# A change to a kernel

A Trainium2 kernel in Tile. Each change is traced through the code before it is run; then its result is given, and at the end why.

## The inputs

From the reference program:

~~~python
D_MODEL = 1024
BATCH = 1
SEQ = 1024
DEPTH = 1
DEC_BATCH = 8
DEC_SEQ = 16
PAST_LEN = 128
CHUNK = 64
LEFT_CHUNKS = 8
ATTN_REACH = LEFT_CHUNKS * CHUNK
N_HEADS_A = 8
HEAD_DIM_A = 64
D_A = N_HEADS_A * HEAD_DIM_A
REL_CLIP = 128
N_REL = 2 * REL_CLIP + 1
MLP_CHUNK = 128
N_GROUPS_B = 4
D_B = 512
GROUP_DIM_B = D_B // N_GROUPS_B
D_FF = ((8 * D_MODEL // 3 + 255) // 256) * 256
CONV_W = 3
N_BRANCH = 2
D_IN = 3 * D_A + 2 * D_B + N_BRANCH * D_MODEL
EPS = 1e-6
kernel_name = 'streaming_band_attn_spatial_gating_convffn'
_first_inputs = setup_inputs
_narrow_inputs = setup_inputs
~~~

The reference program's inputs, by name, type and shape:

~~~text
x_prompt: float32 [1, 1024, 1024]
x_sample: float32 [8, 16, 1024]
cache_attn_k: float32 [1, 8, 128, 8, 64]
cache_attn_v: float32 [1, 8, 128, 8, 64]
cache_ffn_conv: float32 [1, 8, 2, 2816]
c_prompt: float32 [1, 1024]
c_sample: float32 [8, 1024]
norm1_g: float32 [1, 1024]
norm2_g: float32 [1, 1024]
w_ada: float32 [1, 1024, 6144]
b_ada: float32 [1, 6144]
w_in: float32 [1, 1024, 4608]
q_norm_g: float32 [1, 64]
k_norm_g: float32 [1, 64]
rel_bias: float32 [1, 8, 257]
v_norm_g: float32 [1, 512]
w_spatial: float32 [1, 4, 128, 128]
b_spatial: float32 [1, 4, 128]
w_out_a: float32 [1, 512, 1024]
w_out_b: float32 [1, 512, 1024]
w_out: float32 [1, 1024, 1024]
w_ffn_in: float32 [1, 1024, 5632]
ffn_conv_w: float32 [1, 3, 2816]
ffn_conv_b: float32 [1, 2816]
w_ffn_out: float32 [1, 2816, 1024]
~~~

## The kernel

This version passes the check below. Parts that the changes do not touch are left out, as marked.

~~~python
from contextlib import ExitStack
from itertools import zip_longest
import concourse.bass as bass
import concourse.tile as tile
from concourse import mybir
from concourse._compat import with_exitstack
from concourse.masks import make_identity
F32 = mybir.dt.float32
F32R = mybir.dt.float32r
AF = mybir.ActivationFunctionType
ALU = mybir.AluOpType
AX = mybir.AxisListType
P = 128
D = 1024
KD = D // P
SEQ = 1024
NTP = SEQ // P
NT = NTP + 1
TOK = NT * P
CH = 384
NC = TOK // CH
QB = TOK // 4
DB, DS = 8, 16
H, DH = 8, 64
DA = H * DH
NPAIR = H // 2
NREL = 257
BAND = 640
DFF = 2816
NF = DFF // P
EPS = 1e-6
NEG = -1.0e30
@with_exitstack
def tile_layer(ctx: ExitStack, tc: tile.TileContext, io):
    nc = tc.nc
    pe, act, dve, pool, sp = nc.tensor, nc.scalar, nc.vector, nc.gpsimd, nc.sync
    ctx_h = ExitStack()
    const = ctx.enter_context(tc.tile_pool(name="const", bufs=1))
    xp = ctx.enter_context(tc.tile_pool(name="xp", bufs=1))
    wp = ctx.enter_context(tc.tile_pool(name="wp", bufs=9))
    wst = ctx.enter_context(tc.tile_pool(name="wst", bufs=5))
    slot = ctx.enter_context(tc.tile_pool(name="slot", bufs=14))
    psums = ctx.enter_context(ExitStack())
    banks = {}
    def psum_phase(mm, tp, s):
        psums.close()
        pl = psums.enter_context(tc.tile_pool(name=f"psum{mm}{tp}{s}", bufs=1, space=bass.MemoryType.PSUM))
        banks.update(pool=pl, mm=mm, tp=tp, s=s)
    psum_phase(3, 3, 1)
    dram = ctx.enter_context(tc.tile_pool(name="dram", bufs=1, space=bass.MemoryType.DRAM))
    def dap(t, off, ap):
        return bass.AP(tensor=t.tensor, offset=t.offset + off, ap=ap)
    def stile(n, name, dt=F32):
        t = slot.tile([P, 1152], dt, tag="s", name=name)
        return t[:, :n]
    def mmps(name, n=512):
        return banks["pool"].tile([P, 512], F32, tag="mm", name=name, bufs=banks["mm"])[:, :n]
    def tpps(name, n=512):
        return banks["pool"].tile([P, 512], F32, tag="tp", name=name, bufs=banks["tp"])[:, :n]
    def sps2(name):
        return banks["pool"].tile([P, 2, 512], F32, tag="s", name=name, bufs=banks["s"])
    def split(hi, lo, src, eng=None):
        act.activation(hi, src, AF.Copy)
        (eng or dve).tensor_tensor(lo, src, hi.bitcast(F32), ALU.subtract)
    def load_w(src, shape, name, eng=None):
        n = 1
        for s in shape:
            n *= s
        st = wst.tile([P, 512], F32, tag="wst", name=f"{name}s")
        dst = st[:, :n]
        if len(shape) == 2:
            dst = dst.rearrange("p (a b) -> p a b", a=shape[0])
        if len(shape) == 3:
            dst = dst.rearrange("p (c a b) -> p c a b", c=shape[0], a=shape[1])
            for i in range(shape[0]):
                sp.dma_start(dst[:, i], src[:, i])
        else:
            sp.dma_start(dst, src)
        w = wp.tile([P, 2, 512], F32R, tag="w", name=name)
        split(w[:, 0, :n], w[:, 1, :n], st[:, :n], eng)
        return w
    def mm3(ps, pairs):
        n = len(pairs)
        for i, (ah, al, bh, bl) in enumerate(pairs):
            pe.matmul(ps, lhsT=ah, rhs=bh, start=(i == 0), stop=False)
            pe.matmul(ps, lhsT=ah, rhs=bl, start=False, stop=False)
            pe.matmul(ps, lhsT=al, rhs=bh, start=False, stop=(i == n - 1))
    def mm_tok(ps, xT, w, t, n):
        c, o = divmod(t * P, CH)
        hi, lo = xT[0][c], xT[1][c]
        mm3(ps, [(hi[:, k, o:o + P], lo[:, k, o:o + P], w[k][:, 0, :n], w[k][:, 1, :n]) for k in range(len(w))])
    def mm_feat(ps, xT, w, o, c):
        hi, lo = xT[0][c], xT[1][c]
        mm3(ps, [(w[k][:, 0, o:o + P], w[k][:, 1, o:o + P], hi[:, k, :], lo[:, k, :]) for k in range(len(w))])
    def new_xT(name):
        return [[xp.tile([P, KD, CH], F32R, tag=f"x{a}{c}", name=f"{name}{a}{c}") for c in range(NC)] for a in range(2)]
    ident = const.tile([P, P], F32, name="ident")
    make_identity(nc, ident)
    mhalf = const.tile([P, 4], F32, name="mhalf")
    pool.memset(mhalf, -0.5)
    def rstd_of(ss, n, width, pl, name):
        r = pl.tile([P, n], F32, tag=f"rs{n}", name=name, bufs=3)
        pool.tensor_scalar(r, ss, 1.0 / width, EPS, ALU.mult, ALU.add)
        pool.tensor_tensor(r, r, mhalf[:, 0:n], ALU.pow)
        return r
    NPAR = 2 * KD + KD + KD + 4 * NF + 1
    parT = const.tile([P, P], F32, name="parT")
    G2 = const.tile([P, KD, 9], F32, name="G2")
    S2 = const.tile([P, KD, 9], F32, name="S2")
    ada_d = dram.tile([3, P, 512], F32, name="ada_d")
    mb_d = dram.tile([KD, P, TOK], F32, name="mb_d")
    ga_d = dram.tile([KD, P, TOK], F32, name="ga_d")
    x1_d = dram.tile([TOK, D], F32, name="x1_d")
    aT_d = [dram.tile([P, TOK], F32, name=f"aT_d{f}") for f in range(NF)]
    rel_d = dram.tile([H, 512], F32, name="rel_d")
    relx_d = dram.tile([H, P, 512], F32, name="relx_d")
    x_p = io["x_prompt"].rearrange("b s d -> (b s) d")
    x_s = io["x_sample"].rearrange("b s d -> (b s) d")
    def xrows(t):
        return x_p[t * P:(t + 1) * P, :] if t < NTP else x_s
    w_in = io["w_in"][0]
    w_ada = io["w_ada"][0]
    cond = ctx_h.enter_context(tc.tile_pool(name="cond", bufs=1))
    cT = cond.tile([P, KD, 32], F32, name="cT")
    bp = ctx_h.enter_context(tc.tile_pool(name="bp", bufs=1))
    G1 = bp.tile([P, KD, 9], F32, name="G1")
    S1 = bp.tile([P, KD, 9], F32, name="S1")
    craw = stile(D, "craw")
    parr = cond.tile([P, P], F32, name="parr")
# ... lines 130 to 132 left out
    def load_x(c):
        buf = xp.tile([P, 3, D], F32, tag=f"x{c}2", name=f"xin{c}") if c < 2 else None
        for t in range(3 * c, 3 * c + 3):
            xts[t] = stile(D, f"x{t}") if buf is None else buf[:, t - 3 * c, :]
            sp.dma_start(xts[t], xrows(t))
            little()
            yield
    small = []
    def little():
        if small:
            sp.dma_start(*small.pop(0))
    def feat_rows(t):
        return t.rearrange("o (f p) -> (o f) p", p=P)
# ... lines 146 to 148 left out
    for src, n in rowsrc:
# ... lines 150 to 153 left out
    def load_ada(q):
        for u in (0, 2, 1, 3):
            dst = stile(D, f"adaw0_{q}_{u}").rearrange("p (k n) -> p k n", k=4)
            c0 = (u // 2) * D + q * 256
            r0 = (u % 2) * 512
            sp.dma_start(dst, w_ada[r0:r0 + 512, c0:c0 + 256].rearrange("(k r) n -> r k n", k=4))
            little()
            ada_u[q, u] = dst
            yield
    def both(*gens):
        for _ in zip_longest(*gens):
            pass
    both(load_ada(0), load_x(0))
    def load_block(src, n0, n, name, nk=KD, eng=None):
        return [load_w(src[k * P:(k + 1) * P, n0:n0 + n], [n], f"{name}_{k}", eng) for k in range(nk)]
    def load_pairs(src, n0, name, nk=KD):
        w = []
        for k in range(0, nk, 2):
            t = load_w(src[k * P:(k + 2) * P, n0:n0 + 256].rearrange("(k r) n -> r k n", k=2), [2, 256], f"{name}_{k}")
            w += [t[:, :, 0:256], t[:, :, 256:512]]
        return w
# ... lines 175 to 177 left out
    ps = tpps("cps")
# ... lines 179 to 181 left out
    def normalise(xt, pl, jk, nm):
        ss = pl.tile([P, 1], F32, tag="ss", name=f"{nm}ss", bufs=4)
        act.activation(jk, xt, AF.Square, accum_out=ss)
        r = rstd_of(ss, 1, D, pl, f"{nm}r")
        dve.tensor_scalar(xt, xt, r, None, ALU.mult)
    def transpose_k(c, k, xs, nm):
        ps = tpps(f"{nm}ps{c}_{k}", CH)
        for i in range(3):
            pe.transpose(ps[:, i * P:(i + 1) * P], xs[i][:, k * P:(k + 1) * P], ident)
        return ps
    def modulate(xT, c, k, x, G, S, pl, nm, tag="modt", bufs=3):
        npr = CH if c < NC - 1 else CH - P
        t = pl.tile([P, CH], F32, tag=tag, name=f"{nm}t{c}_{k}", bufs=bufs)
        hi, lo = xT[0][c][:, k, :], xT[1][c][:, k, :]
# ... lines 196 to 221 left out
    def ada_T(sb, g):
        pst = tpps(f"adat{g}")
        for b in range(4):
            pe.transpose(pst[:, b * P:(b + 1) * P], sb[:, b * P:(b + 1) * P], ident)
        return pst.rearrange("p (b j r) -> p j b r", b=4, j=4)
    def bc9(v):
        return v.unsqueeze(2).to_broadcast([P, KD, 9])
    h1T = new_xT("h1T")
    wv = []
    NE = 5
    vbps = [mmps(f"vbps{t}") for t in range(3)]
    jps = sps2("jps").rearrange("p a b -> p (a b)")
    def mm_tok_k(ps, xT, w, t, k, n):
        c, o = divmod(t * P, CH)
        ah, al = xT[0][c][:, k, o:o + P], xT[1][c][:, k, o:o + P]
        pe.matmul(ps, lhsT=ah, rhs=w[:, 0, :n], start=(k == 0), stop=False)
        pe.matmul(ps, lhsT=ah, rhs=w[:, 1, :n], start=False, stop=False)
        pe.matmul(ps, lhsT=al, rhs=w[:, 0, :n], start=False, stop=(k == KD - 1))
    def vb_early(q, c):
        for k in (2 * q, 2 * q + 1):
            for t in range(3 * c, min(3 * c + 3, NE)):
                mm_tok_k(vbps[t], h1T, wv[k], t, k, 512)
    def load_wv(q):
        for k in (2 * q, 2 * q + 1):
            wv.append(load_w(w_in[k * P:(k + 1) * P, 2048:2560], [512], f"wv_{k}", pool))
    def ada_mm(q):
        ps = tpps(f"adaps0_{q}", P)
        for k in range(KD):
            for j in range(4):
                pe.matmul(ps[32 * j:32 * j + 32, :], lhsT=cT[:, k, :], rhs=ada_u[q, 2 * (j // 2) + k // 4][:, k % 4, (j % 2) * P:(j % 2 + 1) * P], start=(k == 0), stop=(k == KD - 1))
        return ps
    def shift_scale(q, ps):
        sb = bp.tile([P, P], F32, tag="adasb", name=f"adasb0_{q}", bufs=2)
        dve.tensor_copy(sb, ps)
        pst = tpps(f"adat0_{q}", P)
        pe.transpose(pst, sb, ident)
        pv = pst.rearrange("p (j r) -> p j r", j=4)
        qs = slice(2 * q, 2 * q + 2)
        def per_feature(v):
            return v[:, qs].unsqueeze(2).to_broadcast([P, 2, 9])
        dve.tensor_tensor(G1[:, qs, :], pv[:, 2:4, 0:9], per_feature(adab[:, KD:]), ALU.add)
        dve.tensor_tensor(G1[:, qs, :], G1[:, qs, :], per_feature(n1g), ALU.mult)
        dve.tensor_tensor(S1[:, qs, :], pv[:, 0:2, 0:9], per_feature(adab[:, 0:KD]), ALU.add)
    def modulate_q(c, q):
        for k in (2 * q, 2 * q + 1):
            modulate(h1T, c, k, xk[c][k], G1, S1, bp, "h1")
    xk = []
    ps0 = ada_mm(0)
    ps = tpps("parps")
# ... lines 271 to 278 left out
    qgc = const.tile([P, 1], F32, name="qgc")
# ... lines 280 to 334 left out
    if True:
        vg = bp.tile([P, 512], F32, name="vg")
        sp.dma_start(vg, dap(io["v_norm_g"], 0, [[0, P], [1, 512]]))
        bsp = bp.tile([P, 4, P], F32, name="bsp")
# ... lines 339 to 341 left out
        wsT = bp.tile([P, 4, P], F32, name="wsT")
        ps = tpps("wsps")
# ... lines 344 to 347 left out
        wss = bp.tile([P, 4, P], F32, name="wss")
# ... lines 349 to 352 left out
        def mix_tile(t, vn):
            ws = wsT if t < NTP else wss
            mp = tpps(f"mixps{t}")
            for g in range(4):
                pe.matmul(mp[:, g * P:(g + 1) * P], lhsT=vn[:, g * P:(g + 1) * P], rhs=ws[:, g, :], start=True, stop=True)
            for g in range(4):
                md, ms, bs = mix[g][:, t * P:(t + 1) * P], mp[:, g * P:(g + 1) * P], bsp[:, g, :]
                if t == NTP:
                    md, ms = md.rearrange("p (b s) -> p b s", b=DB), ms.rearrange("p (b s) -> p b s", b=DB)
                    bs = bsp[:, g, 0:DS].unsqueeze(1).to_broadcast([P, DB, DS])
                dve.tensor_tensor(md, ms, bs, ALU.add)
# ... lines 364 to 371 left out
        for t in range(NT):
# ... lines 373 to 377 left out
            gv = bp.tile([P, 512], F32, tag="gv", name=f"gv{t}", bufs=2)
            act.activation(gv, ps, AF.Gelu_apprx_tanh)
            vn = bp.tile([P, 512], F32, tag="vn", name=f"vn{t}", bufs=2)
            ss = bp.tile([P, 1], F32, tag="ss", name=f"vss{t}", bufs=4)
# ... lines 382 to 391 left out
        for g in range(4):
# ... lines 393 to 395 left out
            for c in range(NC):
# ... lines 397 to 399 left out
                u = bp.tile([P, 512], F32, tag="gv", name=f"u{g}_{c}", bufs=2)[:, :CH]
# ... lines 401 to 415 left out
        for blk in range(4):
# ... lines 417 to 435 left out
        for _ in ada_steps:
# ... lines 437 to 439 left out
    with tc.tile_pool(name="atp", bufs=1) as atp:
        kg = atp.tile([P, DH], F32, name="kg")
# ... lines 442 to 447 left out
        def out_rows(new, cached, t, c0, n):
            if t < NTP:
                return io[new].rearrange("o b s h d -> (o b s) (h d)")[(t - 4) * P:(t - 3) * P, c0:c0 + n]
            return io[cached].rearrange("o b s h d -> (o b s) (h d)")[:, c0:c0 + n]
# ... lines 452 to 469 left out
        def project_qk(p):
# ... lines 471 to 495 left out
            for t in range(NT):
                ps = mmps(f"qkps{p}_{t}", 2 * P)
                mm_tok(ps, h1T, w, t, 2 * P)
                qk = atp.tile([P, 2 * P], F32, tag="qk", name=f"qk{p}_{t}", bufs=3)
                act.activation(qk, ps, AF.Square)
                ss = atp.tile([P, 4], F32, tag="ss4", name=f"ss{p}_{t}", bufs=3)
# ... lines 502 to 515 left out
        def softmax_rows(s, ssum, m):
            dve.tensor_scalar(m, m, -1.0, None, ALU.mult)
            act.activation(s, s, AF.Exp, bias=m, accum_out=ssum)
            dve.reciprocal(ssum, ssum)
            dve.tensor_scalar(s, s, ssum, None, ALU.mult)
        def load_bias(p):
            bias = []
            for e in range(2):
                h = 2 * p + e
                b = atp.tile([P, BAND], F32, tag="bias", name=f"bias{h}", bufs=2)
                for i in range(2):
                    sp.dma_start(b[:, 192 * i:192 * (i + 1)], dap(rel_d, h * 512, [[0, P], [1, 192]]))
                sp.dma_start(b[:, 384:640], dap(relx_d, h * P * 512 + 254, [[511, P], [1, 256]]))
                pool.memset(b[0:64, 576:640], NEG)
                pool.memset(b[64:128, 0:64], NEG)
                bias.append(b)
            return bias
        def halves(e):
            return slice(64 * e, 64 * e + 64), slice(64 - 64 * e, 128 - 64 * e)
        qls = [atp.tile([P, 2, P], F32R, name=f"ql{i}") for i in range(2)]
        for ql in qls:
            pool.memset(ql.bitcast(F32), 0.0)
        def queries(p, t):
            qd = atp.tile([P, 2, P], F32R, tag="qd", name=f"qd{p}_{t}", bufs=2)
            ql = qls[t % 2]
            q = qf[:, t * P:(t + 1) * P]
            asked.add((p, t))
            act.activation(qd, q.unsqueeze(1).to_broadcast([P, 2, P]), AF.Copy)
            for e in range(2):
                hs, os_ = halves(e)
                pool.tensor_tensor(ql[hs, e, :], q[hs], qd[hs, e, :].bitcast(F32), ALU.subtract)
                dve.tensor_copy(qd[os_, e, :], q[hs])
            return qd, ql
        def attend(p, t, e, out):
# ... lines 550 to 556 left out
            L = min(BAND, (t + 1) * P)
# ... lines 558 to 568 left out
            s = atp.tile([P, BAND], F32, tag="sc", name=f"sc{p}_{t}_{e}", bufs=2)
            st = atp.tile([P, 4], F32, tag="st", name=f"st{p}_{t}_{e}", bufs=5)
# ... lines 571 to 573 left out
            pT = atp.tile([P, BAND], F32, tag="pT", name=f"pT{p}_{t}_{e}", bufs=3)
# ... lines 575 to 590 left out
        def sample_setup():
            qs = stile(DB * NPAIR * 32 + P, "qbd")
            bc, bn = qs[:, DB * NPAIR * 32:], atp.tile([P, DS], F32, name="bn")
# ... lines 594 to 603 left out
        def sample(b):
# ... lines 605 to 621 left out
            s = atp.tile([P, BAND], F32, tag="sc", name=f"ssc{b}", bufs=2)
            st = atp.tile([P, 4], F32, tag="st", name=f"sst{b}", bufs=5)
            dve.tensor_tensor_reduce(out=s[:, 0:P], in0=sps[:, 0, 0:P], in1=bc, scale=1.0, scalar=-3.0e38, op0=ALU.add, op1=ALU.max, accum_out=st[:, 0:1])
            pool.memset(s[:, P:2 * P], NEG)
            dve.tensor_tensor_reduce(out=s[:, P + DS * b:P + DS * (b + 1)], in0=sps[:, 1, DS * b:DS * (b + 1)], in1=bn, scale=1.0, scalar=-3.0e38, op0=ALU.add, op1=ALU.max, accum_out=st[:, 2:3])
            dve.tensor_tensor(st[:, 0:1], st[:, 0:1], st[:, 2:3], ALU.max)
            softmax_rows(s[:, :2 * P], st[:, 1:2], st[:, 0:1])
            yield
            tp2 = tpps(f"spt{b}")
            for i in range(2):
                pe.transpose(tp2[:, i * P:(i + 1) * P], s[:, i * P:(i + 1) * P], ident)
            pT = atp.tile([P, BAND], F32, tag="pT", name=f"spT{b}", bufs=3)
            act.activation(pT[:, :2 * P], tp2[:, :2 * P], AF.Copy)
            yield
            o = tpps(f"so{b}")
            for a in range(NPAIR):
                rs = slice(32 * a, 32 * a + 32)
                pe.matmul(o[rs, 0:P], lhsT=pT[:, 32 * a:32 * a + 32], rhs=ckv[:, DA + a * P:DA + (a + 1) * P], start=True, stop=False)
                pe.matmul(o[rs, 0:P], lhsT=pT[:, P + 32 * a:P + 32 * a + 32], rhs=sv[:, a * P:(a + 1) * P], start=False, stop=True)
            ob = atp.tile([P, P], F32, tag="qk", name=f"sob{b}", bufs=3)
            dve.tensor_copy(ob, o[:, 0:P])
            yield
            ot = tpps(f"sot{b}")
            pe.transpose(ot[:, 0:P], ob, ident)
            for e in range(2):
                hs = slice(64 * e, 64 * e + 64)
                dve.tensor_copy(oaS[hs, :, DS * b:DS * (b + 1)], ot[hs, 0:P].rearrange("p (a e q) -> p a e q", a=NPAIR, e=2)[:, :, e, :])
            yield
        def gate_a(blk):
            wg = load_pairs(w_in, 2560 + 256 * blk, f"wga{blk}")
            for i in range(2):
                for c in range(NC):
                    ps = mmps(f"gaps{blk}_{i}_{c}", CH)
                    mm_feat(ps, h1T, wg, i * P, c)
                    g = wst.tile([P, 512], F32, tag="wst", name=f"ga{blk}_{i}_{c}")[:, :CH]
                    act.activation(g, ps, AF.Copy)
                    sp.dma_start(ga_d[2 * blk + i, :, c * CH:(c + 1) * CH], g)
                    yield
        for _ in project_v(0):
            pass
        qf = stile(SEQ, "qf")
        sqk = stile(2 * P * NPAIR, "sqk")
        sqT = sqk[:, 0:DA].rearrange("p (a t) -> p a t", a=NPAIR)
        skT = sqk[:, DA:2 * DA].rearrange("p (a t) -> p a t", a=NPAIR)
        qks = [project_qk(p) for p in range(NPAIR)]
        for _ in range(NT):
            next(qks[0])
        gates = (x for blk in range(4) for x in gate_a(blk))
        v23 = project_v(1)
        def rest(p):
            return [(qks[p], 0.3)] * 2
        def qk(p, n=NT):
            return [(qks[p], 2.7)] * n
        def gate(n):
            return [(gates, 3.9)] * n
        v = [(v23, 2.6)] * NT
        fills = [qk(1, 2) + rest(0) + qk(1, NT - 2),
                 v[:2] + rest(1) + v[2:] + qk(2),
                 qk(3, 2) + rest(2) + qk(3, NT - 2),
                 gate(2) + rest(3) + gate(22)]
        live = []
        def step():
            for g in list(live):
                if next(g, live) is live:
                    live.remove(g)
        for p in range(NPAIR):
            out = {}
            units = [(attend(p, t, e, out), 0.4 + min(t + 1, 5) / 5) for t in range(NTP) for e in range(2)]
            if p == NPAIR - 1:
                su = [(sample(b), 0.8) for b in range(DB)]
                units = units[:4] + [u for i in range(DB) for u in (units[4 + i], su[i])] + units[4 + DB:]
            fill = fills[p]
            share = sum(f[1] for f in fill) / sum(u[1] for u in units)
            owed = 0.0
            for u, w in units:
                step()
                next(u)
                live.append(u)
                owed += w * share
                while fill and owed >= 0.5 * fill[0][1]:
                    f, w = fill.pop(0)
                    next(f)
                    owed -= w
            for f, w in fill:
                next(f)
        while live:
            step()
    def gate_rows(g, j, gp, gs):
        base = (g * P + 32 * j) * 512
        sp.dma_start(gp, dap(ada_d, base, [[0, P], [1, 512]]))
        for b in range(DB):
            sp.dma_start(gs[DS * b:DS * (b + 1), :], dap(ada_d, base + (1 + b) * 512, [[0, DS], [1, 512]]))
    psum_phase(6, 2, 0)
    oah = [[], []]
    for p in range(NPAIR):
        hi, lo = stile(TOK, f"oah{p}", F32R), stile(TOK, f"oal{p}", F32R)
        for c in range(NC):
            cs = slice(c * CH, (c + 1) * CH)
            if c < NC - 1:
                split(hi[:, cs], lo[:, cs], oaT[p][:, cs])
            else:
                split(hi[:, c * CH:SEQ], lo[:, c * CH:SEQ], oaT[p][:, c * CH:SEQ])
                split(hi[:, SEQ:], lo[:, SEQ:], oaS[:, p, :])
        oah[0].append(hi)
        oah[1].append(lo)
    mT = new_xT("mT")
    w_a = io["w_out_a"][0]
    with tc.tile_pool(name="mp", bufs=1) as mp_:
        for j in range(KD):
# ... lines 731 to 737 left out
            for c in range(NC):
                cs = slice(c * CH, (c + 1) * CH)
                ps = mmps(f"paps{j}_{c}", CH)
                mm3(ps, [(wa[k][:, 0, i * P:(i + 1) * P], wa[k][:, 1, i * P:(i + 1) * P], oah[0][k][:, cs], oah[1][k][:, cs]) for k in range(4)])
                m = mp_.tile([P, CH], F32, tag="m", name=f"m{j}_{c}", bufs=3)
                dve.tensor_tensor(m, ps, sga[:, cs], ALU.mult)
                pool.tensor_tensor(m, m, mb[:, cs], ALU.add)
                split(mT[0][c][:, j, :], mT[1][c][:, j, :], m)
    NV = 306
    def staged(name, n=512):
        return wst.tile([P, 512], F32, tag="wst", name=name)[:, :n]
    class Operands:
        def __init__(self, u):
            self.u, self.g, self.r = u, {}, {}
        def raws(self, names):
            for n in names:
                self.r[n] = stile(4 * QB, f"raw{n}{self.u}").rearrange("p (k n) -> p k n", k=4)
        def slots(self, names):
            for n in names:
                self.g[n] = [stile(4 * QB, f"op{n}{self.u}", F32R).rearrange("p (k n) -> p k n", k=4)]
        def chunks(self, c, names):
            ts = [xp.tile([P, 10, QB], F32R, tag=f"x{a}{c}", name=f"op{self.u}{a}{c}") for a in range(2)]
            for i, n in enumerate(names[:4]):
                self.g[n] = [ts[i // 2][:, 4 * (i % 2):4 * (i % 2) + 4, :]]
            self.g[names[4]] = [t[:, 8:10, :] for t in ts]
        def at(self, op, k):
            r = []
            for part in "hl":
                g = self.g[op + part]
                r.append(g[0][:, k, :] if len(g) == 1 else g[k // 2][:, k % 2, :])
            return r
        def sum(self, dst, x, y, op, a=0, b=QB):
            dve.tensor_tensor(*(self.r[n][:, :, a:b] for n in (dst, x, y)), op)
        def split(self, op, src):
            h, l, r = self.g[op + "h"], self.g[op + "l"], [self.r[src]]
            n = max(len(h), len(l))
            for i in range(n):
                hh, ll, rr = (g[i] if len(g) == n else g[0][:, 2 * i:2 * i + 2, :] for g in (h, l, r))
                act.activation(hh, rr, AF.Copy)
                dve.tensor_tensor(ll, rr, hh.bitcast(F32), ALU.subtract)
        def modulated(self, name, k, x, o, on_act=True):
            t = self.r[name][:, k % 4, o:o + x.shape[-1]]
            if on_act:
                act.activation(t, x, AF.Identity, bias=S2[:, k, 0:1], scale=G2[:, k, 0:1])
            else:
                dve.tensor_scalar(t, x, G2[:, k, 0:1], S2[:, k, 0:1], ALU.mult, ALU.add)
        def modulated_samples(self, name, h, x, o):
            t = self.r[name][:, :, o:o + P].rearrange("p k (b s) -> p k b s", b=DB)
            ks = slice(4 * h, 4 * h + 4)
            for v, src, op in ((G2, x.rearrange("p (k b s) -> p k b s", k=4, b=DB), ALU.mult), (S2, t, ALU.add)):
                dve.tensor_tensor(t, src, v[:, ks, 1:9].unsqueeze(3).to_broadcast([P, 4, DB, DS]), op)
    def x1_T(ts, k, nm):
        ps = tpps(f"h2ps{nm}_{k}", P * len(ts))
        for i, t in enumerate(ts):
            pe.transpose(ps[:, i * P:(i + 1) * P], x1[t][:, k * P:(k + 1) * P], ident)
        return ps
    opnd = [Operands(0), Operands(1)]
    RAWS = ["11", "12", "21", "22"]
    SUMS = {"S1": ("S1", "21", "22", ALU.add), "S3": ("21", "11", "21", ALU.subtract), "S2": ("11", "S1", "11", ALU.subtract), "S4": ("12", "12", "11", ALU.subtract)}
    HOME = {"A11": "11", "A12": "12", "A22": "22", "S1": "S1", "S3": "21", "S2": "11", "S4": "12"}
    def sums(o, names, a=0, b=QB):
        for n in names:
            o.sum(*SUMS[n], a, b)
    def low_slot(o, n):
        o.slots([n + "l"])
        o.split(n, HOME[n])
    def operands_0():
        o = opnd[0]
        o.raws(RAWS[:2])
        for k in range(KD):
            o.modulated(RAWS[k // 4], k, x1_T((0, 1, 2), k, "0")[:, 0:QB], 0)
        yield
        o.raws(RAWS[2:])
        o.chunks(0, ("A11h", "A11l", "A12h", "A12l", "A22h"))
        o.split("A11", "11")
        yield
        for k in range(KD):
            o.modulated(RAWS[2 + k // 4], k, x1_T((2, 3, 4), k, "1")[:, 32:32 + QB], 0)
        o.split("A12", "12")
        yield
        o.raws(["S1"])
        sums(o, ("S1", "S3", "S2"))
        o.chunks(1, ("A22l", "S1h", "S3h", "S2h", "S4h"))
        o.split("A22", "22")
        yield
        sums(o, ("S4",))
        low_slot(o, "S2")
        yield
        low_slot(o, "S1")
        low_slot(o, "S3")
        yield
        low_slot(o, "S4")
        yield
    def operands_1():
        o = opnd[1]
        o.raws(RAWS)
        for k in range(KD):
            ps = x1_T((4, 5, 6), k, "2")
            o.modulated(RAWS[k // 4], k, ps[:, 64:64 + QB], 0)
            o.modulated(RAWS[2 + k // 4], k, ps[:, 64 + QB:], 0)
        for n in ("A11", "A12"):
            o.slots((n + "h", n + "l"))
            o.split(n, HOME[n])
        yield
        o.raws(["S1"])
        for h in range(2):
            ps = tpps(f"h2psS_{h}")
            for i in range(4):
                pe.transpose(ps[:, i * P:(i + 1) * P], x1[NTP][:, (4 * h + i) * P:(4 * h + i + 1) * P], ident)
            o.modulated_samples(RAWS[2 + h], h, ps, QB - P)
        sums(o, ("S1", "S3", "S2", "S4"), QB - P, QB)
        yield
        for h in range(2):
            ps = tpps(f"h2psL_{h}")
            for i in range(4):
                k = 4 * h + i
                pe.transpose(ps[:, i * P:(i + 1) * P], x1[NTP - 1][:, k * P:(k + 1) * P], ident)
                o.modulated(RAWS[2 + h], k, ps[:, i * P:(i + 1) * P], 32, i % 2 == 0)
        sums(o, ("S1", "S3", "S2"), 0, QB - P)
        o.chunks(2, ("A22h", "A22l", "S1h", "S3h", "S2h"))
        low_slot(o, "S2")
        low_slot(o, "S1")
        sums(o, ("S4",), 0, QB - P)
        low_slot(o, "S3")
        o.split("A22", "22")
        o.slots(["S4h"])
        low_slot(o, "S4")
        yield
    g1pool = ExitStack()
    ow = g1pool.enter_context(tc.tile_pool(name="ow", bufs=1))
    g1p, g1s, junk2 = (ow.tile([P, D], F32, name=n) for n in ("g1p", "g1s", "junk2"))
    for j in range(2):
        gate_rows(1, j, g1p[:, 512 * j:512 * (j + 1)], g1s[:, 512 * j:512 * (j + 1)])
    x1 = [stile(D, f"x1_{t}") for t in range(NT)]
    w_o = io["w_out"][0]
    ops0, ops1 = operands_0(), operands_1()
    wo, cur = None, None
    done = set()
    last = NTP - 1
    for blk, t in [(0, t) for t in range(6)] + [(1, t) for t in range(NT)] + [(0, 6), (0, 8), (0, 7)]:
        if blk != cur:
            wo, cur = load_block(w_o, 512 * blk, 512, f"wo{blk}_{t}"), blk
        bs = slice(512 * blk, 512 * (blk + 1))
        xr = ow.tile([P, 512], F32, tag="xr", name=f"xr{blk}_{t}", bufs=4)
        sp.dma_start(xr, xrows(t)[:, bs])
        ps = mmps(f"mxps{blk}_{t}")
        mm_tok(ps, mT, wo, t, 512)
        gt = g1p if t < NTP else g1s
        dve.tensor_tensor(x1[t][:, bs], ps, gt[:, bs], ALU.mult)
        (pool if t < 6 else dve).tensor_tensor(x1[t][:, bs], x1[t][:, bs], xr, ALU.add)
        if t in done:
            sp.dma_start(x1_d[t * P:(t + 1) * P, :], x1[t])
            normalise(x1[t], ow, junk2, f"x1n{t}")
        done.add(t)
        if blk == 1 and t >= 2:
            next(ops0, None)
        if blk == 0 and t in (6, 8):
            next(ops1)
    g1pool.close()
    fp = ctx.enter_context(tc.tile_pool(name="fp", bufs=1))
    glast = fp.tile([P, 512], F32, name="glast")
    ccT = fp.tile([P, 3, P], F32, name="ccT")
    def vtile(name, n=QB):
        return fp.tile([P, NV], F32, tag="v", name=name, bufs=16)[:, :n]
    wfi = io["w_ffn_in"][0].rearrange("(h k p) (a n) -> h p k a n", h=2, p=P, a=2)
    wfo = io["w_ffn_out"][0]
    ccr = staged("ccr").rearrange("p (a b) -> p a b", b=P)
    pool.memset(ccr[:, 2, :], 0.0)
    ccsrc = io["cache_ffn_conv"].rearrange("o b j (f p) -> (o b j f) p", p=P)
    for i in range(3):
        n = min(P, 2 * DB * NF - i * P)
        sp.dma_start(ccr[0:n, i, :], ccsrc[i * P:i * P + n, :])
    ps = tpps("ccps")
    for i in range(3):
        pe.transpose(ps[:, i * P:(i + 1) * P], ccr[:, i, :], ident)
    dve.tensor_copy(ccT, ps[:, 0:3 * P].rearrange("p (a b) -> p a b", a=3))
    ccv = ccT.rearrange("p a b -> p (a b)")[:, 0:2 * DB * NF].rearrange("p (b j f) -> p f b j", b=DB, j=2)
    pool.memset(glast[:, 18 * NF:], 0.0)
    glv = glast[:, 0:18 * NF].rearrange("p (r f) -> p f r", f=NF)
    def up_weights(f, W):
        raw = {}
        for h in range(2):
            for a in range(2):
                t = staged(f"b{f}_{h}{a}")
                sp.dma_start(t.rearrange("p (k n) -> p k n", k=4), wfi[h, :, :, a, f * P:(f + 1) * P])
                raw[h, a] = t
        b11, b12, b21, b22 = raw[0, 0], raw[0, 1], raw[1, 0], raw[1, 1]
        def put(name, src):
            w = wp.tile([P, 2, 512], F32R, tag="w", name=f"w{name}_{f}")
            split(w[:, 0, :], w[:, 1, :], src)
            W[name] = w
        put("B11", b11)
        yield
        put("B21", b21)
        t3 = staged(f"t3_{f}")
        pool.tensor_tensor(t3, b22, b12, ALU.subtract)
        pool.tensor_tensor(b12, b12, b11, ALU.subtract)
        t1 = b12
        yield
        t2 = staged(f"t2_{f}")
        pool.tensor_tensor(t2, b22, t1, ALU.subtract)
        put("T2", t2)
        yield
        put("T1", t1)
        pool.tensor_tensor(b21, b21, t2, ALU.subtract)
        yield
        put("T3", t3)
        yield
        put("T4", b21)
        yield
        put("B22", b22)
        yield
    def product(ps, u, op, w, begin):
        n = 0
        for k in range(4):
            hi, lo = opnd[u].at(op, k)
            ks = slice(k * P, (k + 1) * P)
            for wj, x in ((0, hi), (0, lo), (1, hi)):
                pe.matmul(ps, lhsT=w[:, wj, ks], rhs=x, start=(begin and n == 0), stop=(n == 11), skip_group_check=True)
                n += 1
    halo = [None]
    def gate_rows_in(f, c, fill):
        gp = vtile(f"gp{f}_{c}", NV)
        if c == 0:
            pool.memset(gp[:, 0:2], 0.0)
        else:
            pool.tensor_copy(gp[:, 0:2], halo[0][:, QB:QB + 2])
        halo[0] = gp
        npr = min(QB, SEQ - c * QB)
        fill(gp[:, 2:2 + npr], 0, npr)
        sg = None
        if npr < QB:
            sg = gp[:, npr + 2:npr + 2 + DB * 18].rearrange("p (b s) -> p b s", b=DB)
            fill(sg[:, :, 2:18], npr, QB)
            dve.tensor_copy(sg[:, :, 0:2], ccv[:, f, :, :])
            dve.tensor_copy(glv[:, f, 0:2], gp[:, npr:npr + 2])
            dve.tensor_copy(glv[:, f, 2:18].rearrange("p (b j) -> p b j", b=DB), sg[:, :, 16:18])
        return gp, sg, npr
    def conv(f, c, gp, sg, npr):
        w0, w1, w2, bb = convw[:, 0, f:f + 1], convw[:, 1, f:f + 1], convw[:, 2, f:f + 1], convb[:, f:f + 1]
        gc = vtile(f"gc{f}_{c}")
        parts = [(gp[:, 0:npr], gp[:, 1:npr + 1], gp[:, 2:npr + 2], gc[:, :npr])]
        if sg is not None:
            parts.append((sg[:, :, 0:16], sg[:, :, 1:17], sg[:, :, 2:18], gc[:, npr:].rearrange("p (b s) -> p b s", b=DB)))
        for a0, a1, a2, g in parts:
            act.activation(g, a0, AF.Identity, bias=bb, scale=w0)
            dve.scalar_tensor_tensor(g, a1, w1, g, ALU.mult, ALU.add)
            dve.scalar_tensor_tensor(g, a2, w2, g, ALU.mult, ALU.add)
        act.activation(gc, gc, AF.Gelu_apprx_tanh)
        return gc
    def gated(f, c, gc, up):
        dve.tensor_tensor(gc, gc, up, ALU.mult)
        sp.dma_start(aT_d[f][:, c * QB:(c + 1) * QB], gc)
    def unit(f, u, W):
        ca, cb = 2 * u, 2 * u + 1
        X, Y, Z = (mmps(f"{n}{f}_{u}", QB) for n in "XYZ")
        product(X, u, "A11", W["B11"], True)
        x1c = vtile(f"x1c{f}_{u}")
        act.activation(x1c, X, AF.Copy)
        yield
        product(Y, u, "A12", W["B21"], True)
        def sum_in(dst, a, b):
            y, x = Y[:, a:b], x1c[:, a:b]
            if len(dst.shape) == 3:
                y, x = (v.rearrange("p (b s) -> p b s", b=DB) for v in (y, x))
            dve.tensor_tensor(dst, y, x, ALU.add)
        gca = conv(f, ca, *gate_rows_in(f, ca, sum_in))
        yield
        product(X, u, "S2", W["T2"], False)
        u2 = vtile(f"u2{f}_{u}")
        act.activation(u2, X, AF.Copy)
        yield
        product(Z, u, "S1", W["T1"], True)
        yield
        product(X, u, "S3", W["T3"], False)
        u3 = vtile(f"u3{f}_{u}")
        act.activation(u3, X, AF.Copy)
        upb = vtile(f"upb{f}_{u}")
        dve.tensor_tensor(upb, Z, u3, ALU.add)
        yield
        product(X, u, "A22", W["T4"], False)
        def copy_in(dst, a, b):
            src = X[:, a:b]
            if len(dst.shape) == 3:
                src = src.rearrange("p (b s) -> p b s", b=DB)
            act.activation(dst, src, AF.Copy)
        gcb = conv(f, cb, *gate_rows_in(f, cb, copy_in))
        gated(f, cb, gcb, upb)
        yield
        product(Z, u, "S4", W["B22"], False)
        dve.tensor_tensor(u2, Z, u2, ALU.add)
        gated(f, ca, gca, u2)
        yield
    def conv_rows():
        tp = tpps("glt")
        for i in range(4):
            pe.transpose(tp[:, i * P:(i + 1) * P], glast[:, i * P:(i + 1) * P], ident)
        glo = staged("glo").rearrange("p (i n) -> p i n", i=4)
        dve.tensor_copy(glo, tp.rearrange("p (i n) -> p i n", i=4))
        cp = io["o_cp"].rearrange("o b j (f p) -> (o b j f) p", p=P)
        cs_ = io["o_cs"].rearrange("o b j (f p) -> (o b j f) p", p=P)
        n0 = 2 * NF
        sp.dma_start(cp, glo[0:n0, 0, :])
        sp.dma_start(cs_[0:P - n0, :], glo[n0:P, 0, :])
        for i in range(1, 4):
            n = min(P, 18 * NF - i * P)
            sp.dma_start(cs_[i * P - n0:i * P - n0 + n, :], glo[0:n, i, :])
    def down_steps():
        for g in range(3):
            ts = range(3 * g, 3 * g + 3)
            acc, ops = {}, {}
            def weights(f):
                a = load_w(aT_d[f][:, g * CH:(g + 1) * CH], [CH], f"a{g}_{f}")
                w = [load_w(wfo[f * P:(f + 1) * P, hf * 512:(hf + 1) * 512], [512], f"wfo{g}_{f}_{hf}") for hf in range(2)]
                ops[f] = a, w
            def step(f, t, hf):
                a, w = ops[f]
                o = slice((t - 3 * g) * P, (t - 3 * g + 1) * P)
                if f == 0:
                    acc[t, hf] = mmps(f"fops{t}_{hf}")
                for i, (x, y) in enumerate(((0, 0), (0, 1), (1, 0))):
                    pe.matmul(acc[t, hf], lhsT=a[:, x, o], rhs=w[hf][:, y, :], start=(f == 0 and i == 0), stop=(f == NF - 1 and i == 2))
            weights(0)
            for f in range(NF - 2):
                if f:
                    weights(f)
                for t in ts:
                    for hf in range(2):
                        step(f, t, hf)
                        if g == 0 and f == 0:
                            yield
                if g == 0 and f == 0:
                    conv_rows()
                    g2p, g2s = stile(D, "g2p"), stile(D, "g2s")
                    for j in range(2):
                        gate_rows(2, 2 + j, g2p[:, 512 * j:512 * (j + 1)], g2s[:, 512 * j:512 * (j + 1)])
            for f in (NF - 2, NF - 1):
                weights(f)
            for t in ts:
                xr = stile(D, f"x1r{t}")
                sp.dma_start(xr, x1_d[t * P:(t + 1) * P, :])
                y = stile(D, f"y{t}")
                gt = g2p if t < NTP else g2s
                dst = io["o_yp"].rearrange("b s d -> (b s) d")[t * P:(t + 1) * P, :] if t < NTP else io["o_ys"].rearrange("b s d -> (b s) d")
                for hf in range(2):
                    for f in (NF - 2, NF - 1):
                        step(f, t, hf)
                    hs = slice(512 * hf, 512 * (hf + 1))
                    dve.tensor_tensor(y[:, hs], acc[t, hf], gt[:, hs], ALU.mult)
                    dve.tensor_tensor(y[:, hs], y[:, hs], xr[:, hs], ALU.add)
                    sp.dma_start(dst[:, hs], y[:, hs])
    W = [{} for _ in range(NF)]
    ws = [up_weights(f, W[f]) for f in range(NF)]
    for _ in ws[0]:
        pass
    prev = None
    for f in range(NF):
        nxt = ws[f + 1] if f + 1 < NF else iter(())
        for u in range(2):
            g = unit(f, u, W[f])
            for i in range(5):
                next(g)
                if prev is not None and i < 2:
                    next(prev)
                if (f, u, i) == (0, 0, 2):
                    for _ in ops1:
                        pass
                if u == 1 or i >= 3:
                    next(nxt, None)
                if (f, u) == (NF - 1, 1) and i >= 2:
                    next(down)
            prev = g
        if f == NF - 2:
            down = down_steps()
    for _ in range(2):
        next(prev)
        next(down)
    for _ in down:
        pass
_INS = ["x_prompt", "x_sample", "cache_attn_k", "cache_attn_v", "cache_ffn_conv", "c_prompt", "c_sample",
        "norm1_g", "norm2_g", "w_ada", "b_ada", "w_in", "q_norm_g", "k_norm_g", "rel_bias", "v_norm_g",
        "w_spatial", "b_spatial", "w_out_a", "w_out_b", "w_out", "w_ffn_in", "ffn_conv_w", "ffn_conv_b", "w_ffn_out"]
_OUTS = [("o_yp", (1, 1024, 1024)), ("o_ys", (8, 16, 1024)), ("o_kp", (1, 1, 512, 8, 64)), ("o_vp", (1, 1, 512, 8, 64)),
         ("o_cp", (1, 1, 2, 2816)), ("o_ks", (1, 8, 16, 8, 64)), ("o_vs", (1, 8, 16, 8, 64)),
         ("o_spv", (1, 8, 16, 4, 128)), ("o_cs", (1, 8, 2, 2816))]
def kernel(**inputs):
    import numpy as _np
    import concourse.bacc as _bacc
    from concourse.bass_utils import run_bass_kernel_spmd as _run
    nc = _bacc.Bacc("TRN2", target_bir_lowering=False, num_devices=1)
    arrays, io = {}, {}
    for name in _INS:
        a = _np.ascontiguousarray(inputs[name])
        arrays[f"in_{name}_dram"] = a
        io[name] = nc.dram_tensor(f"in_{name}_dram", a.shape, mybir.dt.from_np(a.dtype), kind="ExternalInput").ap()
    for name, shape in _OUTS:
        io[name] = nc.dram_tensor(f"{name}_dram", shape, F32, kind="ExternalOutput").ap()
    with tile.TileContext(nc, schedule_with_timeline_sim=True) as tc:
        tile_layer(tc, io)
    r = _run(nc, [arrays], core_ids=[0])
    return tuple(r.results[0][f"{name}_dram"] for name, _ in _OUTS)
~~~

## The check

Each version is built for the chip and then run in the instruction-level simulator with its race detector on. The run must end, and the outputs must be finite and agree with the reference within bounds. A version can fail by a data race, a semaphore race, a deadlock, NaN or inf, wrong values, a read of memory that it has not written, or a refusal by the build. The simulator fills memory that was never written with NaN and refuses most reads of bytes that still belong to an earlier tile. Tile gives a tile its slot at its first write; tiles of one tag take their slots in the order in which the code first writes them, while other ready work may be reordered; a deadlock over slots is found when the kernel is built.

## Change 1, to the kernel above

~~~diff
--- before.py
+++ after.py
@@ -801,65 +801,74 @@
     def low_slot(o, n):
         o.slots([n + "l"])
         o.split(n, HOME[n])
-    def operands_0():
+    def transposed(tag, t, h):
+        ps = tpps(f"h2ps{tag}_{h}")
+        for i in range(4):
+            pe.transpose(ps[:, i * P:(i + 1) * P], x1[t][:, (4 * h + i) * P:(4 * h + i + 1) * P], ident)
+        return ps
+    def between():
         o = opnd[0]
+        yield 2, 0.0
         o.raws(RAWS[:2])
         for k in range(KD):
             o.modulated(RAWS[k // 4], k, x1_T((0, 1, 2), k, "0")[:, 0:QB], 0)
-        yield
+            yield 2, 0.65
         o.raws(RAWS[2:])
         o.chunks(0, ("A11h", "A11l", "A12h", "A12l", "A22h"))
         o.split("A11", "11")
-        yield
+        yield 2, 1.4
+        o.split("A12", "12")
+        yield 4, 1.4
         for k in range(KD):
             o.modulated(RAWS[2 + k // 4], k, x1_T((2, 3, 4), k, "1")[:, 32:32 + QB], 0)
-        o.split("A12", "12")
-        yield
+            yield 4, 0.65
         o.raws(["S1"])
-        sums(o, ("S1", "S3", "S2"))
+        for n in ("S1", "S3", "S2", "S4"):
+            sums(o, (n,))
+            yield 4, 1.4
+        yield 5, 0.0
         o.chunks(1, ("A22l", "S1h", "S3h", "S2h", "S4h"))
         o.split("A22", "22")
-        yield
-        sums(o, ("S4",))
-        low_slot(o, "S2")
-        yield
-        low_slot(o, "S1")
-        low_slot(o, "S3")
-        yield
-        low_slot(o, "S4")
-        yield
-    def operands_1():
+        yield 5, 1.4
+        for n in ("S2", "S1", "S3", "S4"):
+            low_slot(o, n)
+            yield 6, 1.4
         o = opnd[1]
         o.raws(RAWS)
         for k in range(KD):
             ps = x1_T((4, 5, 6), k, "2")
             o.modulated(RAWS[k // 4], k, ps[:, 64:64 + QB], 0)
             o.modulated(RAWS[2 + k // 4], k, ps[:, 64 + QB:], 0)
+            yield 6, 0.95
         for n in ("A11", "A12"):
             o.slots((n + "h", n + "l"))
             o.split(n, HOME[n])
-        yield
+            yield 8, 1.4
         o.raws(["S1"])
         for h in range(2):
-            ps = tpps(f"h2psS_{h}")
+            o.modulated_samples(RAWS[2 + h], h, transposed("S", NTP, h), QB - P)
+            yield 8, 1.4
+        sums(o, ("S1", "S3"), QB - P, QB)
+        yield 8, 1.4
+        sums(o, ("S2", "S4"), QB - P, QB)
+        yield 8, 1.4
+    def last_tile():
+        o = opnd[1]
+        for h in range(2):
+            ps = transposed("L", last, h)
             for i in range(4):
-                pe.transpose(ps[:, i * P:(i + 1) * P], x1[NTP][:, (4 * h + i) * P:(4 * h + i + 1) * P], ident)
-            o.modulated_samples(RAWS[2 + h], h, ps, QB - P)
-        sums(o, ("S1", "S3", "S2", "S4"), QB - P, QB)
-        yield
-        for h in range(2):
-            ps = tpps(f"h2psL_{h}")
-            for i in range(4):
-                k = 4 * h + i
-                pe.transpose(ps[:, i * P:(i + 1) * P], x1[NTP - 1][:, k * P:(k + 1) * P], ident)
-                o.modulated(RAWS[2 + h], k, ps[:, i * P:(i + 1) * P], 32, i % 2 == 0)
-        sums(o, ("S1", "S3", "S2"), 0, QB - P)
+                o.modulated(RAWS[2 + h], 4 * h + i, ps[:, i * P:(i + 1) * P], 32, i % 2 == 0)
+        yield
+        sums(o, ("S1", "S3", "S2", "S4"), 0, QB - P)
         o.chunks(2, ("A22h", "A22l", "S1h", "S3h", "S2h"))
         low_slot(o, "S2")
+        yield
         low_slot(o, "S1")
-        sums(o, ("S4",), 0, QB - P)
+        yield
         low_slot(o, "S3")
+        yield
         o.split("A22", "22")
+        yield
         o.slots(["S4h"])
         low_slot(o, "S4")
         yield
@@ -870,36 +879,114 @@
         gate_rows(1, j, g1p[:, 512 * j:512 * (j + 1)], g1s[:, 512 * j:512 * (j + 1)])
     x1 = [stile(D, f"x1_{t}") for t in range(NT)]
     w_o = io["w_out"][0]
-    ops0, ops1 = operands_0(), operands_1()
-    wo, cur = None, None
-    done = set()
+    wfi = io["w_ffn_in"][0].rearrange("(h k p) (a n) -> h p k a n", h=2, p=P, a=2)
+    def up_weights(f, W):
+        raw = {}
+        for h in range(2):
+            for a in range(2):
+                t = staged(f"b{f}_{h}{a}")
+                sp.dma_start(t.rearrange("p (k n) -> p k n", k=4), wfi[h, :, :, a, f * P:(f + 1) * P])
+                raw[h, a] = t
+        b11, b12, b21, b22 = raw[0, 0], raw[0, 1], raw[1, 0], raw[1, 1]
+        def put(name, src):
+            w = wp.tile([P, 2, 512], F32R, tag="w", name=f"w{name}_{f}")
+            split(w[:, 0, :], w[:, 1, :], src)
+            W[name] = w
+        put("B11", b11)
+        yield
+        put("B21", b21)
+        t3 = staged(f"t3_{f}")
+        pool.tensor_tensor(t3, b22, b12, ALU.subtract)
+        pool.tensor_tensor(b12, b12, b11, ALU.subtract)
+        t1 = b12
+        yield
+        t2 = staged(f"t2_{f}")
+        pool.tensor_tensor(t2, b22, t1, ALU.subtract)
+        put("T2", t2)
+        yield
+        put("T1", t1)
+        pool.tensor_tensor(b21, b21, t2, ALU.subtract)
+        yield
+        put("T3", t3)
+        yield
+        put("T4", b21)
+        yield
+        put("B22", b22)
+        yield
+    W = [{} for _ in range(NF)]
+    ws = [up_weights(f, W[f]) for f in range(NF)]
     last = NTP - 1
-    for blk, t in [(0, t) for t in range(6)] + [(1, t) for t in range(NT)] + [(0, 6), (0, 8), (0, 7)]:
-        if blk != cur:
-            wo, cur = load_block(w_o, 512 * blk, 512, f"wo{blk}_{t}"), blk
-        bs = slice(512 * blk, 512 * (blk + 1))
-        xr = ow.tile([P, 512], F32, tag="xr", name=f"xr{blk}_{t}", bufs=4)
-        sp.dma_start(xr, xrows(t)[:, bs])
-        ps = mmps(f"mxps{blk}_{t}")
-        mm_tok(ps, mT, wo, t, 512)
-        gt = g1p if t < NTP else g1s
-        dve.tensor_tensor(x1[t][:, bs], ps, gt[:, bs], ALU.mult)
-        (pool if t < 6 else dve).tensor_tensor(x1[t][:, bs], x1[t][:, bs], xr, ALU.add)
-        if t in done:
-            sp.dma_start(x1_d[t * P:(t + 1) * P, :], x1[t])
-            normalise(x1[t], ow, junk2, f"x1n{t}")
-        done.add(t)
-        if blk == 1 and t >= 2:
-            next(ops0, None)
-        if blk == 0 and t in (6, 8):
-            next(ops1)
+    by_hand = ctx.enter_context(ExitStack())
+    by_hand.enter_context(tc.manual_schedule(engines={pe.engine, act.engine, dve.engine}))
+    passes = [(0, range(5)), (1, range(NT)), (0, (5, 6, 8, 7))]
+    def wo_tiles(blk, i, wo):
+        for k in range(KD):
+            wo.append(load_w(w_o[k * P:(k + 1) * P, 512 * blk:512 * (blk + 1)], [512], f"wo{i}_{k}"))
+            yield
+    halves_of = {}
+    scaled_at = {}
+    later = []
+    step_n, credit, need = 0, 0.0, None
+    fill = between()
+    need, cost = next(fill)
+    def scale_tile(t, ss):
+        r = rstd_of(ss, 1, D, ow, f"x1n{t}r")
+        later.append((step_n + 3, lambda: dve.tensor_scalar(x1[t], x1[t], r, None, ALU.mult)))
+        scaled_at[t] = step_n + 6
+    def square_tile(t):
+        ss = ow.tile([P, 1], F32, tag="ss", name=f"x1n{t}ss", bufs=4)
+        act.activation(junk2, x1[t], AF.Square, accum_out=ss)
+        later.append((step_n + 1, lambda: scale_tile(t, ss)))
+    def do_later():
+        for e in [e for e in later if e[0] <= step_n]:
+            later.remove(e)
+            e[1]()
+    wos = [[] for _ in passes]
+    loads = [wo_tiles(blk, i, wos[i]) for i, (blk, _) in enumerate(passes)] + [ws[0]]
+    for _ in loads[0]:
+        pass
+    for i, (blk, tiles) in enumerate(passes):
+        for t in tiles:
+            bs = slice(512 * blk, 512 * (blk + 1))
+            xr = ow.tile([P, 512], F32, tag="xr", name=f"xr{blk}_{t}", bufs=4)
+            sp.dma_start(xr, xrows(t)[:, bs])
+            ps = mmps(f"mxps{blk}_{t}")
+            c, o = divmod(t * P, CH)
+            hi, lo = mT[0][c], mT[1][c]
+            for k in range(KD):
+                w = wos[i][k]
+                for n, (a, b) in enumerate(((hi, 0), (hi, 1), (lo, 0))):
+                    pe.matmul(ps, lhsT=a[:, k, o:o + P], rhs=w[:, b, :], start=(k == n == 0), stop=(k == KD - 1 and n == 2))
+                step_n += 1
+                credit = min(credit + 0.68, 0.7)
+                if t == tiles[-1]:
+                    next(loads[i + 1], None)
+                    credit -= 0.68
+                do_later()
+                while credit > 0 and need is not None and scaled_at.get(need, 1 << 20) <= step_n:
+                    need, cost = next(fill, (None, 0))
+                    credit -= cost
+            gt = g1p if t < NTP else g1s
+            dve.tensor_tensor(x1[t][:, bs], ps, gt[:, bs], ALU.mult)
+            (pool if i < 2 else dve).tensor_tensor(x1[t][:, bs], x1[t][:, bs], xr, ALU.add)
+            credit -= 0.7
+            if t in halves_of:
+                sp.dma_start(x1_d[t * P:(t + 1) * P, :], x1[t])
+                later.append((step_n + (2 if i < 2 else 1), lambda t=t: square_tile(t)))
+            halves_of[t] = True
+    for _ in fill:
+        pass
+    while later:
+        step_n += 1
+        do_later()
+    for _ in ws[0]:
+        pass
     g1pool.close()
     fp = ctx.enter_context(tc.tile_pool(name="fp", bufs=1))
     glast = fp.tile([P, 512], F32, name="glast")
     ccT = fp.tile([P, 3, P], F32, name="ccT")
     def vtile(name, n=QB):
         return fp.tile([P, NV], F32, tag="v", name=name, bufs=16)[:, :n]
-    wfi = io["w_ffn_in"][0].rearrange("(h k p) (a n) -> h p k a n", h=2, p=P, a=2)
     wfo = io["w_ffn_out"][0]
     ccr = staged("ccr").rearrange("p (a b) -> p a b", b=P)
     pool.memset(ccr[:, 2, :], 0.0)
@@ -914,39 +1001,6 @@
     ccv = ccT.rearrange("p a b -> p (a b)")[:, 0:2 * DB * NF].rearrange("p (b j f) -> p f b j", b=DB, j=2)
     pool.memset(glast[:, 18 * NF:], 0.0)
     glv = glast[:, 0:18 * NF].rearrange("p (r f) -> p f r", f=NF)
-    def up_weights(f, W):
-        raw = {}
-        for h in range(2):
-            for a in range(2):
-                t = staged(f"b{f}_{h}{a}")
-                sp.dma_start(t.rearrange("p (k n) -> p k n", k=4), wfi[h, :, :, a, f * P:(f + 1) * P])
-                raw[h, a] = t
-        b11, b12, b21, b22 = raw[0, 0], raw[0, 1], raw[1, 0], raw[1, 1]
-        def put(name, src):
-            w = wp.tile([P, 2, 512], F32R, tag="w", name=f"w{name}_{f}")
-            split(w[:, 0, :], w[:, 1, :], src)
-            W[name] = w
-        put("B11", b11)
-        yield
-        put("B21", b21)
-        t3 = staged(f"t3_{f}")
-        pool.tensor_tensor(t3, b22, b12, ALU.subtract)
-        pool.tensor_tensor(b12, b12, b11, ALU.subtract)
-        t1 = b12
-        yield
-        t2 = staged(f"t2_{f}")
-        pool.tensor_tensor(t2, b22, t1, ALU.subtract)
-        put("T2", t2)
-        yield
-        put("T1", t1)
-        pool.tensor_tensor(b21, b21, t2, ALU.subtract)
-        yield
-        put("T3", t3)
-        yield
-        put("T4", b21)
-        yield
-        put("B22", b22)
-        yield
     def product(ps, u, op, w, begin):
         n = 0
         for k in range(4):
@@ -1086,11 +1140,8 @@
                     dve.tensor_tensor(y[:, hs], acc[t, hf], gt[:, hs], ALU.mult)
                     dve.tensor_tensor(y[:, hs], y[:, hs], xr[:, hs], ALU.add)
                     sp.dma_start(dst[:, hs], y[:, hs])
-    W = [{} for _ in range(NF)]
-    ws = [up_weights(f, W[f]) for f in range(NF)]
-    for _ in ws[0]:
-        pass
     prev = None
+    late = last_tile()
     for f in range(NF):
         nxt = ws[f + 1] if f + 1 < NF else iter(())
         for u in range(2):
@@ -1099,14 +1150,15 @@
                 next(g)
                 if prev is not None and i < 2:
                     next(prev)
-                if (f, u, i) == (0, 0, 2):
-                    for _ in ops1:
-                        pass
+                if f == 0 and (u, i) >= (0, 1):
+                    next(late, None)
                 if u == 1 or i >= 3:
                     next(nxt, None)
                 if (f, u) == (NF - 1, 1) and i >= 2:
                     next(down)
             prev = g
+        if f == 0:
+            by_hand.close()
         if f == NF - 2:
             down = down_steps()
     for _ in range(2):
~~~

### Trace

**Step 1. The hunks, in order.**
- Operand builders: `operands_0`/`operands_1` become `transposed`, `between` (yielding a needed tile and a cost) and `last_tile`. Touched: tag "s" (14 slots), xp tags x00..x12, PSUM "tp" (2 banks), `x1`.
- Output projection: `up_weights`, `wfi`, `W`, `ws` move up. `manual_schedule` covers PE, ACT and DVE. Passes become blk 0 over 0–4, blk 1 over 0–8, blk 0 over 5,6,8,7. Weight loads are spread over k, and normalisation is deferred through `later`. Touched: wp (9), wst (5), "mm" (6), ow.
- The old `up_weights`, `W`, `ws` and weight drain are removed.
- FFN loop: `late` is advanced during f = 0, and `by_hand.close()` follows f = 0.

**Step 2. Is the product still the same?** The new matmul loop takes `((hi, 0), (hi, 1), (lo, 0))` for each k. That is `mm3`'s hi·hi, hi·lo, lo·hi. `start=(k == n == 0)` is true for the first of 24 matmuls only, and the stop is at k = 7, n = 2. Transposes fall inside this group, but they target "tp" banks. The Trainium skill on PSUM says a first matmul clears bits over its own 2 KiB bank, so the "mm" sum is untouched.

**Step 3. Do the weights exist, and do nine wp slots suffice?** `loads[0]` is drained, so wos[0] has 8 tiles. At t = 4 of pass 0, trip k reads `wos[0][k]` for the last time and then `next(loads[1], None)` loads wos[1][k]. At k = 0, 7 old + 1 new = 8; k = 3: 4 + 4; k = 7: 0 + 8. Pass 1 does the same at t = 8. Pass 2's last tile is 7, and its eight trips drive `ws[0]`, which has seven yields: B11 at k = 0 through B22 at k = 6. `tiles[-1]` works on a range and on a tuple. At most 8 of 9 slots are live.

**Step 4. wst during `ws[0]`.** b11, b12, b21, b22 and t3 make 5. t2 would be sixth, but b11's last readers are the B11 split and `pool.tensor_tensor(b12, b12, b11, ALU.subtract)`, both earlier in the code. The wo staging tiles are consumed by their splits at once, so t2 gets its slot.

**Step 5. Can a transpose be emitted before its x1 tile is scaled?** If tile 2 ends at step s in pass 1, the square is at s+2, `scale_tile` at s+3, and the DVE multiply at s+6; `scaled_at[2]` is s+9. `do_later()` precedes the fill test. The first `yield 2, 0.0` gates the (0,1,2) transposes; `yield 4, 1.4` after A12 gates (2,3,4); need 6 gates (4,5,6), and tile 5 precedes 6. Need 8 gates the sample transposes.

The drain `for _ in fill` precedes `while later`, which looks reversed. Tile 8 ends at s, its square is at s+1, `scale_tile` at s+2, the multiply at s+5, within tile 7's eight steps. Only tile 7's chain can remain, and `between` never reads x1[7]. The `while later` loop emits it before `last_tile` starts. Parameters bind t in the lambdas and each call of `scale_tile` has its own local r, so no late-binding error arises.

**Step 6. Is x1_d still the unnormalised row?** `sp.dma_start(x1_d..., x1[t])` is emitted after the second half's add and before the multiply. Each tile has both halves by then: 0–4 in passes 0 and 1, 5–8 in passes 1 and 2. Tile orders the in-place multiply after that read.

**Step 7. xp reuse (one buffer per tag).** `chunks(0)` replaces mT chunk 0, read by tiles 0–2, whose second half is in pass 1; need 2 covers that. `chunks(1)` replaces tiles 3–5; tile 5 finishes in pass 2, and `yield 5, 0.0` stands directly before it. `chunks(2)` comes in `last_tile`, after every projection matmul. No live mT data is lost.

**Step 8. Tag "s", 14 slots, DVE/ACT/PE order fixed.** Nine x1 plus raws 11, 12, 21, 22, S1 make 14, whichever order first writes interleave. S2l is the fifteenth tile: `o.split("A22", "22")` has just read raw 22 for the last time. Then S2's split frees 11, S1's frees S1, S3's frees 21, S4's frees 12. Left: 9 x1 + 4 lows. x1[0..3] were last read by (2,3,4) transposes, so 5 + 4 = 9 are live.

Operand 1: four raws give 13; the eight (4,5,6) trips free three x1, leaving 10; A11h/l and A12h/l give 14. Raw S1 is first written in `sums(o, ("S1", "S3"), ...)`, after both `transposed("S", NTP, h)` calls end x1[8]. Still 14. In `last_tile` the "L" transposes free x1[7] for S2l; 11 frees for S1l, S1 for S3l; 21 and 22 then serve S4h and S4l. Every first write finds its release earlier in code order, so fixed queues form no cycle here.

**Step 9. Do moved sums spoil inputs?** S1 = 21 + 22, S3 = 11 − 21 into 21, S2 = S1 − 11 into 11, S4 = 12 − 11 into 12. A11 and A12 are split before these overwrite 11 and 12. A22 reads 22, which no sum writes. In `last_tile` S4 now comes before the lows, but writes only 12, read next by S4's own split. Column ranges 0–159 and 160–287 cover 288.

**Step 10. Are unit 1's operands written before its products?** `late` runs from (0,1). Segments: transposes (0,1), S2 (0,2), S1 (0,3), S3 (0,4), A22 (1,0), S4 (1,1). Unit 1 reads A11 at (1,0) and A12 at (1,1), built in `between`; S2 at (1,2), S1 at (1,3), S3 at (1,4); A22 and S4 only in f = 1 through `prev`. Each precedes its read.

**Step 11. wp and PSUM in f = 0 under fixed order.** W[0] holds 7; `nxt` adds two at u = 0, i = 3, 4, making 9. At (1,0) `next(g)` ends B11_0 before `nxt` writes T2_1; each later trip likewise frees one. X, Y, Z over two units take at most 6 "mm" banks. Each tp tile is emptied before the second next one is needed.

**Step 12. Remaining names.** `staged`, `W`, `wfi` and `last` precede their uses; `wfo` stays. ow closes after the last junk2 and r use is emitted. ow's ss (4) and rs1 (3) have few outstanding. GpSimd adds touch SBUF only. `manual_schedule` is an unseen builder method; its call gives no printed ground for refusal.

**Step 13. Weighing.** No fault follows from these lines. The riskiest new access is operand 1's slot reuse under fixed queues, closed by `transposed("S", NTP, h)` before raw S1 and the "L" transposes before S2l. The remaining doubt is how the builder combines fixed engines with its free ones. The forecast is that the version will pass.

Verdict before the run: it passes the check (chance of passing: 83 in 100).

### Result

The version passed the check.

## Why change 1 passed

A near version deadlocked:

~~~text
DeadlockException: Deadlock detected!
Tile t2_1_9597 (needed by I-9598, InstTensorTensor from kernel.py::905) is waiting for a slot of tag 'wst' of pool 'wst' (bufs=5); all of that tag's slots are held by b1_00_9519, b1_01_9521, b1_10_9523, b1_11_9525, t3_1_9553.
Tile opS1l1_9516 (needed by I-9518, InstTensorTensor from kernel.py::777) is waiting for a slot of tag 's' of pool 'slot' (bufs=14); all of that tag's slots are held by opA11h1_9375, opA11l1_9376, opA12h1_9379, opA12l1_9380, opS1l0_9238, opS2l0_9219, opS2l1_9499, opS3l0_9315, opS4l0_9318, raw111_9323, raw121_9324, raw211_9325, raw221_9326, rawS11_9383.
[cut]
~~~

From that version to this one:

~~~diff
--- before.py
+++ after.py
@@ -860,5 +860,5 @@
                 o.modulated(RAWS[2 + h], 4 * h + i, ps[:, i * P:(i + 1) * P], 32, i % 2 == 0)
         yield
-        sums(o, ("S1", "S3", "S2"), 0, QB - P)
+        sums(o, ("S1", "S3", "S2", "S4"), 0, QB - P)
         o.chunks(2, ("A22h", "A22l", "S1h", "S3h", "S2h"))
         low_slot(o, "S2")
@@ -866,5 +866,4 @@
         low_slot(o, "S1")
         yield
-        sums(o, ("S4",), 0, QB - P)
         low_slot(o, "S3")
         yield
~~~

The deciding place is raw slot 11 in `last_tile`. Tag "s" has 14 slots, all held when S1l needs one, so S1l must take 11's. Raw 11 has two late readers: S2's split and the S4 sum, since S4 is `("12", "12", "11", ALU.subtract)`. Here `sums(o, ("S1", "S3", "S2", "S4"), 0, QB - P)` emits the S4 sum and `low_slot(o, "S2")` emits S2's split, both before `low_slot(o, "S1")`.

The near version put the S4 sum after `low_slot(o, "S1")`. Under `tc.manual_schedule`, which covers `dve.engine`, DVE appears to keep code order: S1l's subtract waited for 11, while the S4 sum that would free 11 stood behind it. The message shows `opS1l1_9516` waiting, with `raw111_9323` among exactly 14 holders and `opS2l1_9499` already placed. The `t2_1_9597` wait is likely secondary: B11's DVE split for f = 1 also stands behind S1l, so `b1_00` stays held.

The earlier passing kernel had the same late S4 order, but no manual schedule, so the ready S4 sum could likely run ahead.

The rule, that a slot's last reader must precede the waiting first write on a fixed queue, comes from the code and the message.

On a chip. No chip run of this version is shown, and a pass in the simulator leaves that open.

The trace in hindsight. One detail of step 8 is wrong: x1[0] and x1[1] are last read by the (0,1,2) transposes, not the (2,3,4) ones, which leaves its count of 9 unchanged. Step 8 came nearest to the deciding place: "11 frees for S1l" holds, and its count of 14 matches the message's holders. It did not list the S4 sum as a reader of 11. Step 9 noticed that "S4 now comes before the lows" and wrote S4 as 12 − 11, but weighed only its write of 12, not that its read of 11 holds the slot that S1l needs, so the protecting move went unexplained. Step 13 named the two transposes before raw S1 and S2l instead. Steps 12 and 13 left `manual_schedule` open; the pass settles that the builder accepts it here. Step 12's "few outstanding" for ow was a guess. How the builder keeps DVE order is likely, not printed.

To carry over. When a change fixes an engine's order over code with full slot tags, list every reader of the tile whose slot is reused, sums included, and check that each is emitted before the new tile's first write.
